# A change to a kernel

A Trainium2 kernel in raw Bass. Each change is traced through the code before it is run; then its result is given, and at the end why.

## The inputs

From the reference program:

~~~python
D_MODEL = 1024
BATCH = 1
SEQ = 256
DEPTH = 2
N_CONV_LAYERS = DEPTH // 2
N_MLA_LAYERS = DEPTH - N_CONV_LAYERS
CONV_WIDTH = 3
V_HEAD_DIM = 128
N_HEADS = D_MODEL // V_HEAD_DIM
QK_NOPE_DIM = 128
QK_ROPE_DIM = 64
KV_LORA_RANK = D_MODEL // 4
Q_LORA_RANK = 3 * D_MODEL // 8
D_FF = -(-8 * D_MODEL // (3 * 256)) * 256
ROPE_THETA = 10000.0
RMS_EPS = 1e-6
Q_BLOCK = 128
DEPTH_2 = 1
EPS = 1e-6
GRID_W = 64
D_MIX = D_MODEL
GLA_HEADS = 4
GLA_DK = 64
GLA_DV = 128
GLA_KEY_WIDTH = GLA_HEADS * GLA_DK
GLA_WIDTH = GLA_HEADS * GLA_DV
GLA_GATE_RANK = 16
GLA_GATE_NORM = 16.0
GLA_CHUNK = 64
ATT_HEADS = 8
ATT_KV_HEADS = 2
ATT_HEAD_DIM = 64
ATT_WIDTH = ATT_HEADS * ATT_HEAD_DIM
ATT_KV_WIDTH = ATT_KV_HEADS * ATT_HEAD_DIM
N_GROUPS = 8
EXPERTS_PER_GROUP = 8
N_EXPERTS = N_GROUPS * EXPERTS_PER_GROUP
TOP_K = 2
D_EXPERT = 512
MOE_BLOCK = 128
D_IN = 2336
_drawn_inputs = setup_inputs
def setup_inputs(seed=0):
    out = dict(first_inputs(seed))
    for name, value in second_inputs(seed + 1).items():
        if name != "x":
            out[name + "_2"] = value
    return out
def setup_inputs(seed=0):
    import zlib
    import numpy as np
    out = dict(_drawn_inputs(seed))
    spreads = {}
    factors = {'conv_ffn_norm_g': 3.571,
     'kv_norm_g': 6.471,
     'kv_latent_norm_g': 5.748,
     'mla_norm_g': 8.0,
     'mla_q_norm_g': 8.0,
     'mla_ffn_norm_g': 3.34,
     'gla_up_fwd_bias_2': 3.766,
     'gla_up_bwd_bias_2': 4.036,
     'gla_out_gain_2': 4.461,
     'q_norm_gain_2': 3.543,
     'k_norm_gain_2': 4.444,
     'att_out_gain_2': 4.831,
     'norm2_gain_2': 2.947,
     'b_group_2': 8.0,
     'b_expert_2': 7.219,
     'final_gain_2': 2.826}
    for name, (base, spread) in spreads.items():
        noise = np.random.default_rng([zlib.crc32(name.encode()), seed]).standard_normal(out[name].shape)
        drawn = base * np.exp(spread * noise) if base else spread * noise
        out[name] = __import__('jax').numpy.asarray(drawn.astype(out[name].dtype))
    for name, factor in factors.items():
        out[name] = (out[name] * factor).astype(out[name].dtype)
    return out
~~~

## The kernel

This version passes the check below. Parts that the changes do not touch are left out, as marked.

~~~python
import concourse.bass as bass
from concourse import mybir
import numpy as np
F32 = mybir.dt.float32
F32R = mybir.dt.float32r
I32 = mybir.dt.int32
U32 = mybir.dt.uint32
ALU = mybir.AluOpType
ACT = mybir.ActivationFunctionType
AX = mybir.AxisListType.X
P = 128
T = 256
TT = T // P
D = 1024
KD = D // P
EPS = 1e-6
DFF = 2816
JC = D // 256
JF = DFF // 256
# ... lines 20 to 32 left out
QUAD = P // CAP
BIG_NEG = -3.0e38
# ... lines 35 to 41 stand in the diff
U_CONV = 0
N_CONV = 4 * JC
U_FFN1 = U_CONV + N_CONV
N_FFN = 3 * JF
U_MLA = U_FFN1 + N_FFN
N_MLA = 14
U_FFN2 = U_MLA + N_MLA
U_WIN = U_FFN2 + N_FFN
N_WIN = 10
U_WOUT = U_WIN + N_WIN
U_MOE = U_WOUT + 4
# ... lines 53 to 55 left out
for _name, _n in (("conv_norm", 8), ("conv_w", 24), ("ffn1_norm", 8), ("kv_norm", 8), ("mla_norm", 8),
                  ("ffn2_norm", 8), ("norm1", 8), ("kv_latent", 2), ("q_norm", 3), ("att_out", 4),
                  ("up_f_bias", 2), ("up_b_bias", 2), ("gla_out", 1), ("final_norm", 8), ("norm2", 8)):
    ROWS[_name] = _at
    _at += _n
NROWS = _at
# ... lines 62 to 68 stand in the diff
NCONST = _at
N_EYE = CONST["iota"][0]
def shape_constants():
    c = np.zeros((P, NCONST), np.float32)
    def put(name, a):
        at, n = CONST[name]
        c[:, at:at + n] = a
    p = np.arange(P)
    put("ident", np.eye(P))
    put("iota", np.arange(64)[None, :] + 0 * p[:, None])
    put("before", p[:, None] < p[None, :])
    put("ones", 1.0)
    tri = np.where(p[None, :] <= p[:, None], 0.0, BIG_NEG)
    put("causal", np.concatenate([tri, np.zeros((P, P)), tri], axis=1))
# ... lines 83 to 89 stand in the diff
        row, col = (t // 64).astype(np.float32), (t % 64).astype(np.float32)
        ang = np.concatenate([row[:, None] * inv, col[:, None] * inv], axis=1).astype(np.float32)
        at = CONST["ax_cos"][0] + 32 * tt
        c[:, at:at + 32] = np.cos(ang)
        at = CONST["ax_sin"][0] + 32 * tt
        c[:, at:at + 32] = np.sin(ang)
    freq = np.float32(10000.0) ** (-np.arange(0, 64, 2, dtype=np.float32) / np.float32(64))
    put("freq", freq[None, :] + 0 * p[:, None])
    put("half", -0.5)
    return c
def program(nc, a, consts_d, out):
    sems, chained = {}, {}
    def s(name):
        name = chained.get(name, name)
        if name not in sems:
            sems[name] = nc.alloc_semaphore(name)
        return sems[name]
    stages = {}
    for kind, runs in (
# ... lines 109 to 122 left out
        base = 0
        for tag, n in runs:
            stages[f"{tag}_{kind}"] = (f"all_{kind}", base)
            base += n
    for sem, runs in (
# ... lines 128 to 130 left out
        base = 0
        for tag, n in runs:
            stages[tag], chained[tag] = (sem, base), sem
            base += n
    def mark(name, n):
        sem, base = stages.get(name, (name, 0))
        return s(sem), base + n
    def sb(name, shape, dt=F32):
# ... lines 139 to 152 stand in the diff
    assert nc.lookup_mloc(wr).addr + 4 * KD * (NG + NE) >= behind + 4 * D
# ... lines 154 to 167 stand in the diff
          for q, name in enumerate(("oT_hi", "oT_lo"))]
    def const(name):
        at, n = CONST[name]
        return cst[:, at:at + n]
    ident = const("ident")
    def col(name, i=0):
        return pcol[:, ROWS[name] + i:ROWS[name] + i + 1]
    def wk(at, n):
        assert at + n <= WORK
        return work[:, at:at + n]
    def bank(b, n=512, at=0):
        return ps[:, b, at:at + n]
    def num(u, i=None):
        return u if i is None else i * RAW + u
    def load(sp, u, unit, i=None):
        src, n = unit
        if u >= RAW:
            sp.wait_ge(s("raw_read"), num(u - RAW + 1, i))
        sp.dma_start(raw[:, u % RAW, 0:n], src).then_inc(s(f"raw_full{u % RAW}"), 16)
    def load_pair(sp, q, unit):
        if q < 2:
# ... lines 189 to 240 stand in the diff
        return pe.matmul(out_ap, stat_lo, mov_hi, start=False, stop=last, skip_group_check=True)
    def keep_busy(pe, n, b):
        for _ in range(n):
            pe.matmul(bank(b), zeros[:, :], zeros[:, None, :].broadcast_to([P, 4, P]), start=True, stop=True, skip_group_check=True)
    def by_channel(pe, u, out_bank, x, i=None, ready=None, halves=False):
        if halves:
            pe.wait_ge(s("first_lo"), 1)
        else:
            unit_ready(pe, u, i)
        hi, lo = weights(u, KD, 256)
        for f in range(2):
            for k in range(KD):
                if halves and f == 0 and k == KD // 2:
                    unit_ready(pe, u, i)
                if ready is not None and f == 0 and k % 2 == 0:
                    pe.wait_ge(*mark(ready, k // 2 + 1))
                last = passes(pe, bank(out_bank, T, f * T), hi[:, k, f * P:(f + 1) * P], lo[:, k, f * P:(f + 1) * P],
                              x[0][:, k, :], x[1][:, k, :], k == 0, k == KD - 1)
        last.then_inc(s("used"), 1)
    def by_token(pe, u, outs, x, chunks, k, c, n, first, last_unit, cols=None, i=None, between=None, ready=None, tiles=range(TT)):
        unit_ready(pe, u, i)
        hi, lo = weights(u, k, c)
        for tt in tiles:
            for part in range(len(outs[tt])):
                for q, ch in enumerate(chunks):
                    if ready is not None and tt == 0 and part == 0 and q % 2 == 0:
                        pe.wait_ge(*mark(ready, ch // 2 + 1))
                    cs = slice(part * n, part * n + n) if cols is None else cols
                    last = passes(pe, outs[tt][part], x[0][:, ch, tt * P:(tt + 1) * P], x[1][:, ch, tt * P:(tt + 1) * P],
                                  hi[:, q, cs], lo[:, q, cs], first and q == 0, last_unit and q == len(chunks) - 1)
                if between is not None and (tt, part) in ((0, 1), (1, 0)):
                    last.then_inc(s("all_acc"), 1)
                    if tt:
                        between()
# ... lines 275 to 280 stand in the diff
            pe.wait_ge(*mark(f"{prev}_h", 3))
        for tt in range(TT):
            for part in range(2):
                pe.matmul(ACC[tt][part][:, 0:P], zeros[:, :], zeros[:, :], start=True, stop=False, skip_group_check=True)
# ... lines 285 to 287 left out
        return a[name][bass.ds(q, 1)].rearrange("a p n -> p (a n)"), a[name].shape[2]
    def conv_unit(kind, j):
# ... lines 290 to 299 stand in the diff
            size[4 * j + q] = UNIT
    for u in range(U_FFN1, U_MLA):
        size[u] = UNIT
    for q, (_, n) in enumerate(mla_units):
        size[U_MLA + q] = n
    for u in range(U_FFN2, U_WIN):
        size[u] = UNIT
    for q, (_, n) in enumerate(win_units):
        size[U_WIN + q] = n
    for q in range(4):
        size[U_WOUT + q] = UNIT
    def ahead_hi(act, u):
        split_hi(act, u + SPLIT, size[u + SPLIT])
    def ahead_lo(dve, u):
        split_lo(dve, u + SPLIT, size[u + SPLIT])
    zeros = sb("zeros", [P, P], F32R)
    sel = sb("sel", [P, TT, P])
# ... lines 317 to 334 left out
        for tt in range(TT):
# ... lines 336 to 339 left out
        pool.tensor_tensor(small[:, 4 + tt:5 + tt], small[:, 2 + tt:3 + tt], const("half")[:, 0:1], ALU.pow).then_inc(s("all_rstd"), 1)
    def norm_pool(pool, tag):
        for tt in range(TT):
# ... lines 343 to 350 left out
        for tt in range(TT):
# ... lines 352 to 354 left out
        for tt in range(TT):
# ... lines 356 to 374 left out
    def add_sums(dve, units_done, prev, split=None):
        for q in range(3):
            if split is not None and q % 2 == 0:
                last = lo_half(dve, split, q // 2)
                if q:
                    last.then_inc(s("raw_read"), 1)
# ... lines 381 to 391 left out
    def both_rstd_pool(pool, tag, at=4):
        pool.wait_ge(*mark(f"{tag}_mean", 1))
        pool.tensor_tensor(small[:, at:at + 2], small[:, 2:4], const("half")[:, 0:1].broadcast_to([P, 2]), ALU.pow).then_inc(s("all_rstd"), 1)
# ... lines 395 to 397 left out
        for tt in range(TT):
# ... lines 399 to 402 left out
        for tt in range(TT):
# ... lines 404 to 410 left out
    def operand_act(act, tag, psum_tag, banks, gain, dst, first=0, at=0, also=None):
        for b, (pb, n) in enumerate(banks):
            act.wait_ge(*mark(psum_tag, at + b + 1))
            if also is not None:
                act.wait_ge(*mark(also, b + 1))
            for q in range(n):
                k = first + 2 * b + q
                last = act.activation(dst[0][:, k, :], bank(pb, T, q * T), ACT.Copy, scale=gain(2 * b + q))
            last.then_inc(s("all_hi"), 1)
    def operand_dve(dve, tag, banks, gain, dst, first=0):
        for b, (pb, n) in enumerate(banks):
            dve.wait_ge(*mark(f"{tag}_hi", b + 1))
            for q in range(n):
                k = first + 2 * b + q
                last = dve.scalar_tensor_tensor(dst[1][:, k, :], bank(pb, T, q * T), gain(2 * b + q),
                                                dst[0][:, k, :].bitcast(F32), ALU.mult, ALU.subtract)
            last.then_inc(s("all_lo"), 1)
    NORM_BANKS = [(0, 2), (1, 2), (2, 2), (3, 2)]
# ... lines 429 to 437 left out
    def parameter_columns(pe, part, b):
# ... lines 439 to 443 left out
        pe.transpose(bank(b, n), work[0:n, ROW_AT + P * part:ROW_AT + P * part + P], ident[0:n, 0:n]).then_inc(s("pcol_T"), 1)
# ... lines 445 to 481 left out
    def conv_act(act):
# ... lines 483 to 488 left out
        for j in range(JC):
            u = conv_first_unit(j)
            def a_hi():
                act.wait_ge(s("cv_y"), 2 * j + 2)
                if j >= 2:
                    act.wait_ge(s("used"), conv_out_unit(j - 2) + 1)
                act.activation(aT_hi[:, j % 2].rearrange("p f t -> p (f t)"), wk(CV + 2048, 512), ACT.Copy)\
                    .then_inc(s("cv_ahi"), 1)
# ... lines 497 to 499 left out
            act.activation(wk(CV, 512), bank(conv_bank(j, 0)), ACT.Copy).then_inc(s("cv_c"), 1)
            ahead_hi(act, u)
            ahead_hi(act, u + 1)
            if j == JC - 1:
                a_hi()
            ahead_hi(act, u + 2)
            if j < JC - 1:
                a_hi()
            if j:
# ... lines 509 to 516 stand in the diff
        dve.tensor_copy(pcol[:, 0:N_FIRST], bank(7, N_FIRST)).then_inc(s("pcol"), 1)
        first_lo(dve)
        dve.wait_ge(s("pcol"), 1)
        operand_dve(dve, "cvx", NORM_BANKS, lambda k: col("conv_norm", k), xT)
        for u in range(1, SPLIT):
            split_lo(dve, u, size[u])
        dve_step(dve, dve.memset(wk(CV + 512, 2 * ZP), 0.0))
        for j in range(JC):
# ... lines 525 to 527 left out
            w = [[col("conv_w", 8 * tap + 2 * j + f) for tap in range(3)] for f in range(2)]
# ... lines 529 to 532 left out
            def a_lo():
                dve.wait_ge(s("cv_ahi"), j + 1)
                dve.tensor_tensor(aT_lo[:, j % 2].rearrange("p f t -> p (f t)"), wk(CV + 2048, 512),
                                  aT_hi[:, j % 2].rearrange("p f t -> p (f t)").bitcast(F32), ALU.subtract)\
                    .then_inc(s("cv_alo"), 1)
# ... lines 538 to 554 left out
            if j == ROWS_AT:
# ... lines 556 to 558 left out
                gain = pcol[:, ROWS["norm1"]:ROWS["norm1"] + KD]
                dve.tensor_tensor(gain, gain, pcol[:, ROWS["final_norm"]:ROWS["final_norm"] + KD], ALU.mult).then_inc(s("norm1_gain"), 1)
            if j == JC - 1:
                a_lo()
            ahead_lo(dve, u + 2)
            if j < JC - 1:
                a_lo()
            if 0 < j < JC - 1:
                ahead_lo(dve, u + 3)
# ... lines 568 to 573 stand in the diff
        other_rows(pe, prev, t)
        def up(u, parity, i=None, ready=None):
            by_channel(pe, u, 2 * parity, xT, i, ready)
            if ready is not None:
                clear_acc(pe, prev)
                rstd_rows_pe(pe, t, RB_BANK)
            by_channel(pe, u + 1, 2 * parity + 1, xT, i)
            if ready is not None:
                pe.wait_ge(s("rb"), rb_turns[t])
        def down(u, slot_j, jj, i=None, last_block=False):
            pe.wait_ge(s(f"{t}_alo"), jj)
            last = by_token(pe, u, ACC, (aT_hi[:, slot_j], aT_lo[:, slot_j]), [0, 1], 2, D, 512, False, last_block, i=i,
                            between=first_rows(pe, t, after) if last_block else None)
            last.then_inc(s("used"), 1)
        up(base, 0, ready=f"{t}x_lo")
        with pe.Fori(0, (JF - 1) // 2) as i:
# ... lines 590 to 592 left out
        down(base + N_FFN - 1, (JF - 1) % 2, JF, last_block=True)
    def ffn_act(act, n, base, prev, gain):
        t = f"ffn{n}"
        squares_act(act, prev, t, 0)
        operand_act(act, f"{t}x", f"{t}_T", NORM_BANKS, gain, xT)
        squares_act(act, prev, t, 1)
        ahead_hi(act, base - 1)
        def gate(jj):
            act.wait_ge(s(f"{t}_g"), jj)
            act.activation(wk(FG, 512), wk(FG + 1024, 512), ACT.Silu).then_inc(s(f"{t}_silu"), 1)
        def a_hi(slot_j, jj, used, i=None):
            act.wait_ge(s(f"{t}_a"), jj)
            if used is not None:
                act.wait_ge(s("used"), num(used, i))
            act.activation(aT_hi[:, slot_j].rearrange("p f t -> p (f t)"), wk(FG + 512, 512), ACT.Copy)\
                .then_inc(s(f"{t}_ahi"), 1)
        ahead_hi(act, base)
# ... lines 610 to 623 stand in the diff
        operand_dve(dve, f"{t}x", NORM_BANKS, gain, xT)
        both_rstd_dve(dve, t)
        rstd_rows_dve(dve, t, 4)
        ahead_lo(dve, base - 1)
# ... lines 628 to 631 left out
        def gate(u, parity, jj0, i=None):
            dve.wait_ge(s("used"), num(u + 1, i))
            if jj0 is not None:
                dve.wait_ge(s(f"{t}_silu"), jj0)
            dve.tensor_tensor(two(wk(FG + 1024, 512)), two(bank(2 * parity)), rb2(2), ALU.mult).then_inc(s(f"{t}_g"), 1)
        def gated(u, parity, jj, jj0, i=None):
            dve.wait_ge(s("used"), num(u + 2, i))
            if jj0 is not None:
                dve.wait_ge(s(f"{t}_ahi"), jj0)
                dve.wait_ge(s(f"{t}_alo"), jj0)
            dve.tensor_tensor(two(wk(FG + 512, 512)), two(bank(2 * parity + 1)), rb2(2), ALU.mult).then_inc(s(f"{t}_u"), 1)
            dve.wait_ge(s(f"{t}_u"), jj)
            dve.wait_ge(s(f"{t}_silu"), jj)
            dve.tensor_tensor(wk(FG + 512, 512), wk(FG + 512, 512), wk(FG, 512), ALU.mult).then_inc(s(f"{t}_a"), 1)
        def a_lo(slot_j, jj):
            dve.wait_ge(s(f"{t}_ahi"), jj)
            dve.tensor_tensor(aT_lo[:, slot_j].rearrange("p f t -> p (f t)"), wk(FG + 512, 512),
                              aT_hi[:, slot_j].rearrange("p f t -> p (f t)").bitcast(F32), ALU.subtract)\
                .then_inc(s(f"{t}_alo"), 1)
        ahead_lo(dve, base)
# ... lines 652 to 666 stand in the diff
                                     small[:, first:first + count], 1.0 / width, EPS, ALU.mult, ALU.add)
        last.then_inc(s("all_mean"), 1)
# ... lines 669 to 678 left out
    CHL = (xT_hi, xT_lo)
# ... lines 680 to 688 left out
        for tt in range(TT):
# ... lines 690 to 716 left out
    def mla_pe(pe):
        u = U_MLA
        other_rows(pe, "ffn1", "mla")
        for q in range(2):
            by_token(pe, u + q, [[bank(4, QR)], [bank(5, QR)]], xS, range(4 * q, 4 * q + 4), 4, QR, QR,
                     q == 0, q == 1, ready="mlaq_lo").then_inc(s("used"), 1)
        def latents(q):
            by_token(pe, u + 2 + q, [[bank(6, 320)], [bank(7, 320)]], xT, range(4 * q, 4 * q + 4), 4, 320, 320,
                     q == 0, q == 1, ready="mlax_lo").then_inc(s("used"), 1)
# ... lines 726 to 820 left out
        for tt in range(TT):
# ... lines 822 to 829 left out
        for half in range(2):
# ... lines 831 to 853 left out
    def mla_act(act):
# ... lines 855 to 875 left out
        def queries_read(done, first, heads, b):
            act.wait_ge(*done)
            act.activation(wk(QN + T * first, T * heads), ps[:, b:b + heads // 2, :].rearrange("p b n -> p (b n)"), ACT.Copy).then_inc(s("qn_read"), 1)
        def keys_read(q, b):
            act.wait_ge(s("keys"), q + 1)
            act.activation(wk(KN + 1024 * q, 1024), ps[:, b:b + 2, :].rearrange("p b n -> p (b n)"), ACT.Copy).then_inc(s("kn_read"), 1)
        def rotated_read(half):
            act.wait_ge(s("qpe_T"), half + 1)
            act.activation(wk(QPT + 512 * half, 512), bank(half), ACT.Copy).then_inc(s("qpt"), 1)
        def head(t):
# ... lines 886 to 894 left out
            if 1 <= t <= HEADS:
# ... lines 896 to 899 left out
                act.activation(wk(PT + 384 * (v % 2), 384), bank(2, 384), ACT.Copy).then_inc(s("pt_read"), 1)
            if t >= 2:
                v = t - 2
                act.wait_ge(s("att"), v + 1)
                act.activation(xT_hi[:, v, :], bank(3, T, T * (v % 2)), ACT.Copy).then_inc(s("at_hi"), 1)
# ... lines 905 to 908 left out
        act.activation(wk(KPT, T), bank(3, T), ACT.Copy).then_inc(s("kpt"), 1)
# ... lines 910 to 912 left out
        for half in range(2):
# ... lines 914 to 931 left out
    def mla_dve(dve):
# ... lines 933 to 941 left out
        for tt in range(TT):
# ... lines 943 to 950 left out
        for tt in range(TT):
# ... lines 952 to 956 left out
        for tt in range(TT):
# ... lines 958 to 966 left out
        def values_read(unit, q):
            dve.wait_ge(s("used"), unit + 1)
# ... lines 969 to 1020 left out
    GROW = 9216
# ... lines 1022 to 1028 stand in the diff
        for tt in range(TT):
            dve.tensor_tensor(h[:, tt, :], h[:, tt, :], wk(GROW, D), ALU.mult).then_inc(s("gained"), 1)
# ... lines 1031 to 1035 left out
        for tt in range(TT):
            dve.tensor_scalar(h[:, tt, :], h[:, tt, :], small[:, 4 + tt:5 + tt], None, ALU.mult).then_inc(s("normed_h"), 1)
        dve.wait_ge(*mark("n1_rstd", 1))
        dve_step(dve, dve.tensor_tensor(small[:, SCALES:SCALES + 2], small[:, 24:26], small[:, 4:6], ALU.mult))
        rstd_rows_dve(dve, "n1", SCALES)
# ... lines 1041 to 1047 stand in the diff
            act.activation(wk(D * tt, D), h[:, tt, :], ACT.Square, accum_out=small[:, 6 + tt:7 + tt]).then_inc(s("all_ssq"), 1)
    def end1_pool(pool):
        both_rstd_pool(pool, "end1")
        pool.wait_ge(*mark("n1_mean", 1))
        pool.tensor_tensor(small[:, 24:26], small[:, 22:24], const("half")[:, 0:1].broadcast_to([P, 2]), ALU.pow).then_inc(s("all_rstd"), 1)
    GQ, GK, GV, SG, ZT, QK, AV = 2048, 2560, 3072, 4096, 5120, 5632, 6912
# ... lines 1054 to 1062 left out
    REF = (CH // 2 - 1, CH // 2)
    LAST = (CH - 1, 0)
# ... lines 1065 to 1075 stand in the diff
        unit_ready(pe, u + 3)
        hi, lo = weights(u + 3, KD, 160)
# ... lines 1078 to 1093 stand in the diff
        halves(8, 4, 0)
        pe.wait_ge(s("qk"), 1)
# ... lines 1096 to 1101 left out
        for tt in range(TT):
# ... lines 1103 to 1130 left out
        for odd in (1, 0):
# ... lines 1132 to 1146 left out
        for tt in range(TT):
# ... lines 1148 to 1167 left out
        for tt in range(TT):
# ... lines 1169 to 1175 left out
    def win_act(act):
# ... lines 1177 to 1181 left out
        for tt in range(TT):
# ... lines 1183 to 1202 left out
        for tt in range(TT):
# ... lines 1204 to 1209 left out
        act.activation(wk(KT, T), bank(2, T), ACT.Copy).then_inc(s("akt"), 1)
# ... lines 1211 to 1217 left out
        for tt in range(TT):
# ... lines 1219 to 1225 left out
        for at, first, n in parts:
# ... lines 1227 to 1229 left out
        for at, first, n in parts:
# ... lines 1231 to 1237 left out
    def rope_tabs_pool(pool):
        pool.wait_ge(s("rowp"), 16 * 4)
        for kind in range(2):
            even, odd = (rowp[:, 64 * kind:64 * kind + 64].rearrange("p (c e) -> p c e", e=2)[:, :, e] for e in range(2))
# ... lines 1242 to 1256 left out
        for tt in range(TT):
# ... lines 1258 to 1262 left out
        for tt in range(TT):
# ... lines 1264 to 1346 left out
    def gla_states_dve(dve):
# ... lines 1348 to 1351 left out
        for q in range(3):
            for d in range(2):
                n = q + 1 if d == 0 else 2 - q
                m = n - 1 if d == 0 else n + 1
                for r in range(2):
# ... lines 1357 to 1359 left out
                    else:
                        prev = wk(A[(5, 8)[d]] + 256 * (m - 1 if d == 0 else m) + DV * r, DV)
                        at = A[2] + 512 * d + T * r + CH * m + LAST[d]
                        last = dve.scalar_tensor_tensor(dst, prev, work[:, at:at + 1], added(d, m, r), ALU.mult, ALU.add)
# ... lines 1364 to 1366 left out
    def gla_sum_dve(dve):
        dve.wait_ge(*mark("past_read", 1))
        dve.wait_ge(*mark("own", 1))
        for tt in range(TT):
            for par in range(2):
                o = lambda v: v.rearrange("p (r q c) -> p r q c", q=2, c=DV)[:, :, par, :]
# ... lines 1373 to 1381 stand in the diff
    def gqa_pe(pe):
        def scores(t):
            c, par = slot(t)
            rows = slice(64 * par, 64 * par + 64)
            for tt in range(TT):
                last = pe.matmul(bank(t % 2, T, T * tt), xw(QT, 1024)[rows, T * c + P * tt:T * c + P * tt + P],
                                 work[rows, KT:KT + T], start=True, stop=True, skip_group_check=True)
            last.then_inc(s("ascores"), 1)
        def turned(v):
            if v:
                pe.wait_ge(s("apt_read"), v)
            for kk in range(TT):
                for tt in range(TT):
                    last = pe.transpose(bank(P_BANK, P, T * kk + P * tt), xw(PB2 + 512 * (v % 2) + T * tt + P * kk, P), ident)
# ... lines 1396 to 1461 left out
        for tt in range(TT):
# ... lines 1463 to 1465 left out
    def gqa_act(act):
        for t in range(AH + 1):
# ... lines 1468 to 1477 left out
            if t == 4:
                act.wait_ge(*mark("past", 1))
                act.activation(blk(0), ps[:, 6:8, :].rearrange("p b n -> p (b n)"), ACT.Copy).then_inc(s("past_read"), 1)
            if t >= 1:
# ... lines 1482 to 1485 left out
                act.activation(xw(PT2 + 512 * (v % 2), 512), bank(P_BANK), ACT.Copy).then_inc(s("apt_read"), 1)
            if t >= 7:
                pair_hi(act, t - 6)
            if t == 1:
                act.wait_ge(*mark("kl_T", 1))
                act.activation(blk(6), ps[:, 4:6, :].rearrange("p b n -> p (b n)"), ACT.Copy).then_inc(s("klt"), 1)
# ... lines 1492 to 1500 left out
        for tt in range(TT):
# ... lines 1502 to 1504 left out
    def gqa_dve(dve):
# ... lines 1506 to 1519 left out
        def gated(tt):
            dve.wait_ge(*mark("g_rstd", tt + 1))
            for q in range(4 * tt, 4 * tt + 4):
                last = dve.scalar_tensor_tensor(wk(OG + P * q, P), wk(OSUM + P * q, P), small[:, 80 + q:81 + q],
                                                wk(SG + P * q, P), ALU.mult, ALU.mult)
            last.then_inc(s("og"), 1)
# ... lines 1526 to 1549 left out
        for tt in range(TT):
# ... lines 1551 to 1571 left out
        for half, b in enumerate((3, 1)):
# ... lines 1573 to 1622 left out
        for tt in range(TT):
# ... lines 1624 to 1627 left out
        for tt in range(TT):
# ... lines 1629 to 1631 left out
    def router_dve(dve):
        def add_part(q):
# ... lines 1634 to 1636 left out
            else:
                dve.wait_ge(s("used"), U_MOE)
# ... lines 1639 to 1683 left out
        def gates(tt):
# ... lines 1685 to 1687 left out
            dve.tensor_tensor(at(30), at(17), at(16), ALU.subtract).then_inc(s("vdiff"), 1)
# ... lines 1689 to 1703 left out
    def by_tile(at, n=1):
# ... lines 1705 to 1713 left out
        for tt in range(TT):
            last = dve.tensor_scalar(wk(GATE + NE * tt, NE), wk(ONE + 128 * tt, NE), by_tile(36)[:, tt, :], None, ALU.mult)
        dve_step(dve, last)
        for tt in range(TT):
# ... lines 1718 to 1756 left out
    def expert_loop(eng, r, step):
        with eng.Fori(0, LOOPS) as i:
# ... lines 1759 to 1763 left out
    def slot_of(d):
        if place(d) == KEPT:
            return kept_slot[:, :, :]
# ... lines 1767 to 1779 stand in the diff
        return at.rearrange("p (s c) -> p s c", s=2)
    def landed(d):
# ... lines 1782 to 1791 left out
    def moe_sp(sp):
        def first_free(k):
            if k == 0:
                sp.wait_ge(s("raw_read"), U_WOUT)
            elif k == 2:
                sp.wait_ge(*mark("osum", 2))
            elif k in (3, 7):
                sp.wait_ge(s("used"), U_WOUT)
            elif k == 4:
                sp.wait_ge(*mark("on_T", 2))
            else:
                sp.wait_ge(s("used"), U_WOUT + 1 + (1, 5, 8, 6).index(k) if k < 9 else U_MOE)
# ... lines 1804 to 1820 left out
        def one_round(r):
# ... lines 1822 to 1845 left out
            for half, sem in ((0, landed(DOUBLES - 1)), (1, s("moe_last"))):
                sp.dma_start(slot_of(DOUBLES - 1)[:, half, :], a["moe_units"][DOUBLES - 1, :, UNIT * half:UNIT * half + UNIT]).then_inc(sem, 16)
# ... lines 1848 to 1967 left out
    def moe_act(act):
# ... lines 1969 to 1975 left out
        def gu_out(at, d, par):
            act.wait_ge(s("moe_read"), doubles_before(at, d + 2))
            act.activation(wk(GU, BLK), bank(par, BLK), ACT.Copy).then_inc(s("gu_read"), 1)
# ... lines 1979 to 1983 left out
        def y_out(at, d, par, b):
            act.wait_ge(s("moe_read"), doubles_before(at, d + 1))
            act.activation(wk(YS + BLK * par, BLK), bank(b, BLK), ACT.Copy).then_inc(s("y_out"), 1)
# ... lines 1987 to 2012 left out
        def last_out(done):
            act.wait_ge(s("moe_read"), done * DOUBLES)
            act.activation(wk(YS + BLK, BLK), bank(0, BLK), ACT.Copy).then_inc(s("y_out"), 1)
# ... lines 2016 to 2024 left out
        def column(at, e, tt, n=1):
# ... lines 2026 to 2088 left out
    def end_act(act, n):
        act.wait_ge(s("combined"), n + 1)
        for tt in range(TT):
            for part in range(2):
                if (tt, part) != (0, 0):
                    act.wait_ge(s("gained_out"), 1 if tt == 0 else 2)
                act.activation(part_of(wk(SQ[0] + D * tt, D), part), part_sums(tt, part), ACT.Square, scale=1.0 / 32,
                               accum_out=small[:, 2 * part + tt:2 * part + tt + 1]).then_inc(s("all_ssq"), 1)
        act.wait_ge(*mark("end_rstd", TT))
        act.activation(h[:, 1, HALF:D], h[:, 1, HALF:D], ACT.Copy, scale=small[:, 7:8]).then_inc(s("result_act"), 1)
# ... lines 2099 to 2101 left out
        for tt in range(TT):
            pool.wait_ge(*mark("end_mean", tt + 1))
            pool.tensor_tensor(small[:, 6 + tt:7 + tt], small[:, 4 + tt:5 + tt], const("half")[:, 0:1], ALU.pow).then_inc(s("all_rstd"), 1)
    def end_dve(dve, n):
        def gained(part):
            dve.tensor_tensor(part_of(h[:, 1, :], part), part_sums(1, part), part_of(frow[:, :], part), ALU.mult).then_inc(s("gained_out"), 1)
# ... lines 2108 to 2136 left out
    with nc.Block() as block:
        def load_rows(eng, names):
            for name, src in names:
# ... lines 2140 to 2144 left out
                eng.dma_start(work[row:row + v.shape[0], at:at + P], v).then_inc(s("first_params" if first else "params"), 16)
        @block.sync
        def _(sp):
# ... lines 2148 to 2150 left out
            sp.dma_start(raw[:, 0, 0:half], first[:, 0:half]).then_inc(s("first_half"), 16)
            sp.dma_start(raw[:, 0, half:UNIT], first[:, half:UNIT]).then_inc(s("raw_full0"), 16)
# ... lines 2153 to 2212 left out
                pool.tensor_tensor(small[:, N2 + tt:N2 + tt + 1], small[:, N2_MEAN + tt:N2_MEAN + tt + 1], const("half")[:, 0:1], ALU.pow)\
# ... lines 2214 to 2312 left out
~~~

## The check

Each version is built for the chip and then run in the instruction-level simulator with its race detector on. The run must end, and the outputs must be finite and agree with the reference within bounds. A version can fail by a data race, a semaphore race, a deadlock, NaN or inf, wrong values, a read of memory that it has not written, or a refusal by the build. The simulator fills memory that was never written with NaN and refuses most reads of bytes that still belong to an earlier tile.

## Change 1, to the kernel above

~~~diff
--- before.py
+++ after.py
@@ -35,7 +35,8 @@
 UNIT = 2048
 RAW = 6
 SPLIT = 3
-RING = RAW + 2 * SPLIT
+LINE = 16
+SPLIT_W = 2 * UNIT + LINE
 SCRATCH = 2048
 KEPT_AT = SCRATCH + 128
 RING_AT = KEPT_AT + 2 * UNIT * 4
@@ -62,7 +63,7 @@
 CONST = {}
 _at = 0
 for _name, _n in (("ident", 128), ("half", 2), ("iota", 64), ("before", 128), ("ones", 128), ("causal", 384),
-                  ("keep_f", 64), ("keep_b", 64), ("fold", 64), ("ax_cos", 64), ("ax_sin", 64),
+                  ("keep_f", 64), ("keep_b", 64), ("ax_cos", 64), ("ax_sin", 64),
                   ("freq", 32)):
     CONST[_name] = (_at, _n)
     _at += _n
@@ -83,7 +84,6 @@
     s, q = p[:, None] % 64, np.arange(64)[None, :]
     put("keep_f", s <= q)
     put("keep_b", s >= q)
-    put("fold", s == q)
     inv = np.float32(10000.0) ** (-np.arange(0, 32, 2, dtype=np.float32) / np.float32(32))
     for tt in range(TT):
         t = tt * P + p
@@ -139,14 +139,28 @@
         return nc.alloc_sbuf_tensor(name, shape, dt)
     kept_slot = sb("kept_slot", [P, 2, UNIT])
     assert nc.lookup_mloc(kept_slot).addr == KEPT_AT
-    ring = sb("ring", [P, RAW + 2 * SPLIT, UNIT])
-    raw = ring[:, 0:RAW, :]
-    w_split = nc.alloc_sbuf_tensor_at("w_split", [P, SPLIT, 2, UNIT], F32R, offset=RING_AT + RAW * UNIT * 4)
-    assert nc.lookup_mloc(ring).addr == RING_AT
-    w_pair = nc.alloc_sbuf_tensor_at("w_pair", [P, RING, UNIT], F32R, offset=RING_AT)
-    def pair_at(q):
-        return ((U_MOE + 2) % RAW, (U_MOE + 4) % RAW, RAW + 2 * (U_WOUT % SPLIT), RAW + 2 * ((U_WOUT + 1) % SPLIT))[q]
-    x_slots = sb("x_slots", [P, 4, UNIT])
+    raw = sb("raw", [P, RAW, UNIT])
+    split = sb("split", [P, SPLIT * SPLIT_W])
+    split_base = nc.lookup_mloc(split).addr
+    assert nc.lookup_mloc(raw).addr == RING_AT and split_base == RING_AT + 4 * RAW * UNIT
+    w_split = nc.alloc_sbuf_tensor_at("w_split", [P, SPLIT * SPLIT_W], F32R, offset=split_base)
+    w_raw = nc.alloc_sbuf_tensor_at("w_raw", [P, RAW, UNIT], F32R, offset=RING_AT)
+    def slot_start(v, odd):
+        line = (split_base + 4 * v * SPLIT_W) // 64 % 2
+        return v * SPLIT_W + LINE * (line != odd)
+    def part(u, half, at, n):
+        at += slot_start(u % SPLIT, still[u]) + UNIT * half
+        return w_split[:, at:at + n]
+    def whole_slot(v):
+        at = slot_start(v, 0)
+        return split[:, at:at + 2 * UNIT].rearrange("p (u n) -> p u n", u=2)
+    def pair_part(q, half):
+        if q < 2:
+            k = (U_MOE + 2 * (q + 1)) % RAW + half
+            return w_raw[:, k, :], raw[:, k, :]
+        v = (U_WOUT + q - 2) % SPLIT
+        at = slot_start(v, 0) + UNIT * half
+        return w_split[:, at:at + UNIT], split[:, at:at + UNIT]
     cst = sb("cst", [P, NCONST])
     wr = sb("wr", [P, KD, NG + NE])
     behind = -(-(nc.lookup_mloc(cst).addr + 4 * CONST["causal"][0]) // 32) * 32
@@ -154,14 +168,17 @@
     late_consts = nc.alloc_sbuf_tensor_at("late_consts", [P, D], F32, offset=behind)
     pcol = sb("pcol", [P, NROWS])
     h = sb("h", [P, TT, D])
-    at = nc.lookup_mloc(x_slots).addr
-    xT_hi, xT_lo, xS_hi, xS_lo = (nc.alloc_sbuf_tensor_at(name, [P, KD, T], F32R, offset=at + 4 * UNIT * q)
-                                  for q, name in enumerate(("xT_hi", "xT_lo", "xS_hi", "xS_lo")))
-    aT_hi = xS_hi[:, 0:4, :].rearrange("p (s f) t -> p s f t", s=2)
-    aT_lo = xS_lo[:, 0:4, :].rearrange("p (s f) t -> p s f t", s=2)
     small = sb("small", [P, 256])
     WORK = 14336
     work = sb("work", [P, WORK])
+    x_slots = sb("x_slots", [P, 4 * UNIT + LINE])
+    x_at = nc.lookup_mloc(x_slots).addr
+    xS_hi, xS_lo, xT_hi, xT_lo = (nc.alloc_sbuf_tensor_at(name, [P, KD, T], F32R, offset=x_at + 4 * UNIT * q)
+                                  for q, name in enumerate(("xS_hi", "xS_lo", "xT_hi", "xT_lo")))
+    xU_hi, xU_lo = (nc.alloc_sbuf_tensor_at(name, [P, KD, T], F32R, offset=x_at + 4 * (UNIT * q + LINE)) for q, name in ((2, "xU_hi"), (3, "xU_lo")))
+    assert x_at % 128 == 0 and nc.lookup_mloc(work).addr % 128 == 0
+    aT_hi = xS_hi[:, 0:4, :].rearrange("p (s f) t -> p s f t", s=2)
+    aT_lo = xS_lo[:, 0:4, :].rearrange("p (s f) t -> p s f t", s=2)
     ps = nc.alloc_psum_tensor("ps", [P, 8, 512], F32)
     OUT_AT = WORK - 2 * KD * T
     oT = [nc.alloc_sbuf_tensor_at(name, [P, KD, T], F32R, offset=nc.lookup_mloc(work).addr + 4 * (OUT_AT + KD * T * q))
@@ -189,52 +206,49 @@
             sp.wait_ge(s("raw_read"), U_WIN + (6, 8)[q])
         else:
             sp.wait_ge(s("used"), U_WIN + 6 + q)
-        sp.dma_start(ring[:, pair_at(q) + 1, :], unit[0]).then_inc(s(f"raw_full{(U_WOUT + q) % RAW}"), 16)
+        sp.dma_start(pair_part(q, 1)[1], unit[0]).then_inc(s(f"raw_full{(U_WOUT + q) % RAW}"), 16)
     def pair_hi(act, q):
         u = U_WOUT + q
         act.wait_ge(s(f"raw_full{u % RAW}"), 16 * (u // RAW + 1))
-        act.activation(w_pair[:, pair_at(q), :], ring[:, pair_at(q) + 1, :], ACT.Copy).then_inc(s("hi_done"), 1)
+        act.activation(pair_part(q, 0)[0], pair_part(q, 1)[1], ACT.Copy).then_inc(s("hi_done"), 1)
     def pair_lo(dve, q):
         dve.wait_ge(s("hi_done"), U_WOUT + q + 1)
-        dve.tensor_tensor(w_pair[:, pair_at(q) + 1, :], ring[:, pair_at(q) + 1, :], w_pair[:, pair_at(q), :].bitcast(F32), ALU.subtract)\
+        dve.tensor_tensor(pair_part(q, 1)[0], pair_part(q, 1)[1], pair_part(q, 0)[0].bitcast(F32), ALU.subtract)\
             .then_inc(s("raw_read"), 1)
     def split_hi(act, u, n, i=None):
         rev = u // RAW + 1
         act.wait_ge(s(f"raw_full{u % RAW}"), 16 * rev if i is None else i * 16 + 16 * rev)
         if u >= SPLIT:
             act.wait_ge(s("used"), num(u - SPLIT + 1, i))
-        act.activation(w_split[:, u % SPLIT, 0, 0:n], raw[:, u % RAW, 0:n], ACT.Copy).then_inc(s("hi_done"), 1)
+        act.activation(part(u, 0, 0, n), raw[:, u % RAW, 0:n], ACT.Copy).then_inc(s("hi_done"), 1)
     def split_lo(dve, u, n, i=None):
         dve.wait_ge(s("hi_done"), num(u + 1, i))
-        dve.tensor_tensor(w_split[:, u % SPLIT, 1, 0:n], raw[:, u % RAW, 0:n],
-                          w_split[:, u % SPLIT, 0, 0:n].bitcast(F32), ALU.subtract).then_inc(s("raw_read"), 1)
+        dve.tensor_tensor(part(u, 1, 0, n), raw[:, u % RAW, 0:n], part(u, 0, 0, n).bitcast(F32), ALU.subtract).then_inc(s("raw_read"), 1)
     def lo_half(dve, u, half):
         n = size[u] // 2
-        at = slice(n * half, n * half + n)
+        at = n * half
         dve.wait_ge(s("hi_done"), u + 1)
-        return dve.tensor_tensor(w_split[:, u % SPLIT, 1, at], raw[:, u % RAW, at], w_split[:, u % SPLIT, 0, at].bitcast(F32), ALU.subtract)
+        return dve.tensor_tensor(part(u, 1, at, n), raw[:, u % RAW, at:at + n], part(u, 0, at, n).bitcast(F32), ALU.subtract)
     def first_hi(act):
         half = UNIT // 2
         act.wait_ge(s("first_half"), 16)
-        act.activation(w_split[:, 0, 0, 0:half], raw[:, 0, 0:half], ACT.Copy).then_inc(s("first_hi"), 1)
+        act.activation(part(0, 0, 0, half), raw[:, 0, 0:half], ACT.Copy).then_inc(s("first_hi"), 1)
         act.wait_ge(s("raw_full0"), 16)
-        act.activation(w_split[:, 0, 0, half:UNIT], raw[:, 0, half:UNIT], ACT.Copy).then_inc(s("hi_done"), 1)
+        act.activation(part(0, 0, half, half), raw[:, 0, half:UNIT], ACT.Copy).then_inc(s("hi_done"), 1)
     def first_lo(dve):
         half = UNIT // 2
         dve.wait_ge(s("first_hi"), 1)
-        dve.tensor_tensor(w_split[:, 0, 1, 0:half], raw[:, 0, 0:half], w_split[:, 0, 0, 0:half].bitcast(F32), ALU.subtract)\
+        dve.tensor_tensor(part(0, 1, 0, half), raw[:, 0, 0:half], part(0, 0, 0, half).bitcast(F32), ALU.subtract)\
             .then_inc(s("first_lo"), 1)
         dve.wait_ge(s("hi_done"), 1)
-        dve.tensor_tensor(w_split[:, 0, 1, half:UNIT], raw[:, 0, half:UNIT], w_split[:, 0, 0, half:UNIT].bitcast(F32), ALU.subtract)\
+        dve.tensor_tensor(part(0, 1, half, half), raw[:, 0, half:UNIT], part(0, 0, half, half).bitcast(F32), ALU.subtract)\
             .then_inc(s("raw_read"), 1)
     def unit_ready(pe, u, i=None):
         pe.wait_ge(s("raw_read"), num(u + 1, i))
     def weights(u, k, c):
         if u >= U_WOUT:
-            return tuple(w_pair[:, pair_at(u - U_WOUT) + half, 0:k * c].rearrange("p (k c) -> p k c", k=k) for half in range(2))
-        v = u % SPLIT
-        return (w_split[:, v, 0, 0:k * c].rearrange("p (k c) -> p k c", k=k),
-                w_split[:, v, 1, 0:k * c].rearrange("p (k c) -> p k c", k=k))
+            return tuple(pair_part(u - U_WOUT, half)[0].rearrange("p (k c) -> p k c", k=k) for half in range(2))
+        return tuple(part(u, half, 0, k * c).rearrange("p (k c) -> p k c", k=k) for half in range(2))
     def passes(pe, out_ap, stat_hi, stat_lo, mov_hi, mov_lo, first, last):
         pe.matmul(out_ap, stat_hi, mov_hi, start=first, stop=False, skip_group_check=True)
         pe.matmul(out_ap, stat_hi, mov_lo, start=False, stop=False, skip_group_check=True)
@@ -275,6 +289,7 @@
         return last
     xT = (xT_hi, xT_lo)
     xS = (xS_hi, xS_lo)
+    xU = (xU_hi, xU_lo)
     ACC = [[bank(4), bank(5)], [bank(6), bank(7)]]
     def clear_acc(pe, prev=None):
         if prev is not None:
@@ -290,10 +305,25 @@
         return packed("conv_units", 4 * j + kind)
     def ffn_unit(n, kind, j):
         return packed(f"ffn{n}_units", j * 3 + kind)
+    def conv_out_unit(j):
+        return U_CONV + (4 * j + 6 if j < JC - 1 else N_CONV - 1)
     mla_units = [packed(name, q) for name, qs in (("dq_units", range(2)), ("dkv_units", range(2)), ("uq_first_units", [0]), ("uq_rope_units", [0]),
                                                   ("ukv_units", [0]), ("uq_last_units", range(2)), ("ukv_units", [1]), ("wo_units", range(4))) for q in qs]
     win_units = [packed("win_units", q) for q in range(3)] + [packed("win_gate_units", 0)] + [packed("win_units", q) for q in range(3, 9)]
     wout_units = [packed("wout_units", q) for q in range(4)]
+    still = [0] * U_MOE
+    for u in range(U_CONV, U_MLA):
+        still[u] = 1
+    for u in range(U_FFN2, U_WIN):
+        still[u] = 1
+    for j in range(JC):
+        still[conv_out_unit(j)] = 0
+    for base in (U_FFN1, U_FFN2):
+        still[base + N_FFN - 1] = 0
+        for j in range(1, JF):
+            still[base + 3 * j + 1] = 0
+    for q in (4, 7, 8):
+        still[U_MLA + q] = 1
     size = [0] * U_MOE
     for j in range(JC):
         for q in range(4):
@@ -509,8 +539,6 @@
                 ahead_hi(act, u + 3)
             if j == ROWS_AT:
                 rope_tables_act(act)
-    def conv_out_unit(j):
-        return U_CONV + (4 * j + 6 if j < JC - 1 else N_CONV - 1)
     def conv_dve(dve):
         norm_dve(dve, "cv")
         dve.wait_ge(s("pcol_T"), 1)
@@ -568,6 +596,7 @@
             if j == ROWS_AT:
                 rope_tables_dve(dve)
     FG = 4096
+    FFN_LOOPS = (JF - 3) // 2
     def ffn_pe(pe, n, base):
         t = f"ffn{n}"
         prev, after = (("cv", "mla"), ("mla", "n1"))[n - 1]
@@ -610,14 +639,17 @@
         ahead_hi(act, base + 1)
         gate(1)
         a_hi(0, 1, None)
-        with act.Fori(0, (JF - 1) // 2) as i:
+        def block(q, u, jj, i=None):
+            split_hi(act, u + SPLIT, size[u + SPLIT], i)
+            gate(jj)
+            a_hi((1 + q) % 2, jj, u, i)
+            split_hi(act, u + SPLIT + 1, size[u + SPLIT + 1], i)
+            split_hi(act, u + SPLIT + 2, size[u + SPLIT + 2], i)
+        with act.Fori(0, FFN_LOOPS) as i:
             for q in range(2):
-                u = base + 2 + 3 * q
-                split_hi(act, u + SPLIT, UNIT, i)
-                gate(i * 2 + (2 + q))
-                a_hi((1 + q) % 2, i * 2 + (2 + q), u, i)
-                split_hi(act, u + SPLIT + 1, UNIT, i)
-                split_hi(act, u + SPLIT + 2, size[u + SPLIT + 2], i)
+                block(q, base + 2 + 3 * q, i * 2 + (2 + q), i)
+        for q in range(2):
+            block(q, base + 2 + 3 * q + FFN_LOOPS * RAW, 2 * FFN_LOOPS + 2 + q)
     def ffn_dve(dve, n, base, gain, prev):
         t = f"ffn{n}"
         add_sums(dve, base, prev, base + 1)
@@ -652,15 +684,18 @@
         gate(base, 0, None)
         gated(base, 0, 1, None)
         a_lo(0, 1)
-        with dve.Fori(0, (JF - 1) // 2) as i:
+        def block(q, u, jj, i=None):
+            split_lo(dve, u + SPLIT - 1, size[u + SPLIT - 1], i)
+            gate(u, (1 + q) % 2, jj, i)
+            split_lo(dve, u + SPLIT, size[u + SPLIT], i)
+            gated(u, (1 + q) % 2, jj + 1, jj, i)
+            a_lo((1 + q) % 2, jj + 1)
+            split_lo(dve, u + SPLIT + 1, size[u + SPLIT + 1], i)
+        with dve.Fori(0, FFN_LOOPS) as i:
             for q in range(2):
-                u = base + 2 + 3 * q
-                split_lo(dve, u + SPLIT - 1, UNIT, i)
-                gate(u, (1 + q) % 2, i * 2 + (1 + q), i)
-                split_lo(dve, u + SPLIT, UNIT, i)
-                gated(u, (1 + q) % 2, i * 2 + (2 + q), i * 2 + (1 + q), i)
-                a_lo((1 + q) % 2, i * 2 + (2 + q))
-                split_lo(dve, u + SPLIT + 1, UNIT, i)
+                block(q, base + 2 + 3 * q, i * 2 + (1 + q), i)
+        for q in range(2):
+            block(q, base + 2 + 3 * q + FFN_LOOPS * RAW, 2 * FFN_LOOPS + 1 + q)
     def rstd_dve(dve, tag, groups, at, n):
         for first, count, width in groups:
             last = dve.tensor_scalar(small[:, at + first - groups[0][0]:at + first - groups[0][0] + count],
@@ -1022,7 +1057,7 @@
     SCALES = 26
     def end1_dve(dve):
         add_sums(dve, U_WIN, "ffn2", U_WIN + 1)
-        operand_dve(dve, "n1x", NORM_BANKS, lambda k: col("norm1", k), xT)
+        operand_dve(dve, "n1x", NORM_BANKS, lambda k: col("norm1", k), xU)
         dve.wait_ge(s("grow"), 16)
         dve.wait_ge(*mark("end1_ssq", 2))
         dve.tensor_scalar(small[:, 2:4], small[:, 0:2], 1.0 / D, EPS, ALU.mult, ALU.add).then_inc(s("all_mean"), 1)
@@ -1041,7 +1076,7 @@
     def end1_act(act):
         squares_act(act, "ffn2", "end1", 0)
         act.wait_ge(s("norm1_gain"), 1)
-        operand_act(act, "n1x", "n1_T", NORM_BANKS, lambda k: col("norm1", k), xT)
+        operand_act(act, "n1x", "n1_T", NORM_BANKS, lambda k: col("norm1", k), xU)
         squares_act(act, "ffn2", "end1", 1)
         for tt in range(TT):
             act.wait_ge(s("gained"), tt + 1)
@@ -1065,11 +1100,11 @@
     def win_pe(pe):
         u = U_WIN
         other_rows(pe, "ffn2", "n1")
-        by_token(pe, u, [[bank(7, 256, 256 * tt)] for tt in range(TT)], xT, range(KD), KD, 256, 256, True, True, ready="n1x_lo")\
+        by_token(pe, u, [[bank(7, 256, 256 * tt)] for tt in range(TT)], xU, range(KD), KD, 256, 256, True, True, ready="n1x_lo")\
             .then_inc(s("used"), 1)
         def halves(unit, b, q):
             outs = [[bank(b + tt, 256, 256 * q)] for tt in range(TT)]
-            by_token(pe, u + unit, outs, xT, range(KD), KD, 256, 256, True, True).then_inc(s("used"), 1)
+            by_token(pe, u + unit, outs, xU, range(KD), KD, 256, 256, True, True).then_inc(s("used"), 1)
         halves(1, 4, 0)
         rstd_rows_pe(pe, "n1", 0)
         halves(2, 4, 1)
@@ -1078,16 +1113,16 @@
         for z in range(2):
             for k in range(KD):
                 last = passes(pe, bank(6, T, T * z), hi[:, k, 16 * z:16 * z + P], lo[:, k, 16 * z:16 * z + P],
-                              xT_hi[:, k, :], xT_lo[:, k, :], k == 0, k == KD - 1)
+                              xU_hi[:, k, :], xU_lo[:, k, :], k == 0, k == KD - 1)
         last.then_inc(s("used"), 1)
-        by_channel(pe, u + 4, 2, xT)
+        by_channel(pe, u + 4, 2, xU)
         pe.wait_ge(*mark("zt", 1))
         for d in range(2):
             for r in range(2):
                 last = pe.matmul(bank(d, T, T * r), up[0:16, d, P * r:P * r + P], work[0:16, ZT + T * d:ZT + T * d + T],
                                  start=True, stop=True, skip_group_check=True)
         last.then_inc(s("logits"), 1)
-        by_channel(pe, u + 5, 3, xT)
+        by_channel(pe, u + 5, 3, xU)
         pe.wait_ge(*mark("qk_read", 1))
         halves(6, 6, 0)
         halves(7, 6, 1)
@@ -1373,9 +1408,9 @@
                 last = dve.tensor_tensor(o(wk(OSUM + 512 * tt, 512)), o(bank(4 + tt)),
                                          wk(A[0] + 512 * par + 256 * tt, 256).rearrange("p (r c) -> p r c", c=DV), ALU.add)
             last.then_inc(s("osum"), 1)
-    QT, KT, PB2, PT2, OA, ON = 4096, ZT, 5120, 6144, 7168, 4096
+    QT, KT, PB2, PT2, OA, ON = 0, ZT, 1024, 2048, 3072, 0
     def xw(at, n):
-        return x_slots[:, :, :].rearrange("p s n -> p (s n)")[:, at:at + n]
+        return x_slots[:, at:at + n]
     def slot(hd):
         return hd % 4, hd // 4
     P_BANK, O_BANK, OG_BANK, ON_BANK = 2, 3, 4, 0
@@ -1767,13 +1802,13 @@
         k = place(d) - (place(d) > KEPT)
         if k in (0, 1, 5):
             at = (U_MOE + 2 * (0, 1, 5).index(k)) % RAW
-            return ring[:, at:at + 2, :]
+            return raw[:, at:at + 2, :]
         if k in (2, 9):
             return wk(0 if k == 2 else OUT_AT, 2 * UNIT).rearrange("p (u n) -> p u n", u=2)
         if k in (3, 4):
-            return x_slots[:, 2:4, :] if k == 4 else x_slots[:, 0:2, :]
-        at = RAW + 2 * ((U_WOUT + 1 + k - 6) % SPLIT)
-        return ring[:, at:at + 2, :]
+            at = 0 if k == 4 else 2 * UNIT
+            return x_slots[:, at:at + 2 * UNIT].rearrange("p (u n) -> p u n", u=2)
+        return whole_slot((U_WOUT + 1 + k - 6) % SPLIT)
     APART_LOADS = 3
     def apart_chunk(k):
         at = (wk(XT2, D), wk(XT2 + D, D), frow[:, :], late_consts[:, :])[k]
~~~

### Trace

1. Hunks in order.
   - Constants: `RING` becomes `LINE = 16` and `SPLIT_W = 4112`; `fold` leaves the table and `shape_constants`.
   - Allocation: `ring` becomes `raw` plus `split`, with F32R aliases `w_split` and `w_raw`; `part`, `whole_slot` and `pair_part` are new. `work` now precedes `x_slots`, xS precedes xT, and `xU` is xT moved by 16 words.
   - Split, pair and `weights` helpers use the new addressing.
   - `still` is a per-unit flag; `conv_out_unit` moves up.
   - FFN loops on ACT and DVE run 4 register trips plus two static blocks.
   - end1 and win use `xU`. The gqa offsets and `slot_of` are rebased.

2. Do the slots stay inside `split`? RING_AT = 2048+128+16384 = 18560, and `split_base` = 18560+49152 = 67712, which is line 1058, even. A slot is 16448 bytes, or 257 lines, so slots 0, 1, 2 start on even, odd, even lines. `slot_start` adds 0 or 16 words. The furthest end is v*4112+16+4096 = (v+1)*4112. No slot touches its neighbour, and 3*4112 = 12336 words is the tensor.

3. Can a unit overwrite its predecessor when the shifts differ? Take u in slot 0 unshifted (lo at 2048..4096) and u+3 shifted (hi at 16..2064). The hi write touches 16 words of u's lo. `act.wait_ge(s("used"), num(u - SPLIT + 1, i))` holds it until u's last matmul. The Trainium skill states that MATMULs complete in program order, so all of u's reads are over. In the other direction the lo write of u+3 waits `hi_done` of u+3, which follows that same wait. Both overlaps are ordered.

4. Do ACT, DVE and PE agree on `still[u]` when a register adds 6i? ACT in the loop writes base+5, 6, 7, 8, 9, 10. The flags are 1, 1, 0, 1, 1, 0, because 7 and 10 are 3j+1. At i = 3 these become 23..28, flags 1, 1, 0, 1, 1, 0. DVE writes base+4..9, flags 0, 1, 1, 0, 1, 1; at i = 3 they are 22..27, the same pattern. The tail has u = base+26 and base+29. ACT writes 29, 30, 31 and 32, 33, 34 with their own flags. Unit 32 has flag 0, which a register loop would have got wrong; it is static here.

5. What of PE, whose Fori still makes 5 trips? Its body is left out. The printed calls around it are `up(base, 0)` (units 0 and 1) and `down(base + N_FFN - 1, ...)` (unit 32), so the five trips cover units 2..31, six per trip. Trip 4 covers 26..31, flags 1, 1, 0, 1, 1, 0, equal to those of 2..7. Unit 32, the exception, lies outside the loop and is static.

6. Tail counts. ACT: `jj` = 2*4+2+q = 10, 11, and the old fifth trip gave 4*2+2+q = 10, 11. `used` gets u = base+26+3q, the old value. `rev = u // RAW + 1` on the static u is 4 more than on the loop's u. DVE: `jj` = 9, 10, then `jj + 1` = 10, 11, the last being JF. Hi and lo sizes for unit U_MLA were UNIT and are now `size[...]`; the dq unit is 4 chunks of QR, as the PE reads. The two engines still treat every unit once.

7. Pairs: U_WOUT = 106, U_MOE = 110. q = 0 gives raw 4, 5; q = 1 gives raw 0, 1; q = 2 and 3 give slots 1 and 2. The q = 2 load waits `used` ≥ U_WIN+8 = 104. The last win unit in slot 1 is 103, finished at 104. For q = 3, unit 104 finishes at 105, the value waited for. `weights` dropped `0:k*c`; the DMA fills all 2048 words, as `size[U_WOUT + q] = UNIT` says, and a wout unit is a full one.

8. MoE slots: k = 6, 7, 8 give slots 2, 0, 1. Their waits are 110 (wout unit 3, slot 2), 106 (win unit 105, slot 0) and 109 (wout unit 2, slot 1). k = 0, 1, 5 give raw 2, 4, 0 with waits `raw_read` 106, `used` 107 and 108. These match the pairs' occupants.

9. x area: xS is words 0..4096, xT 4096..8192, xU 4112..8208, and the tensor has 8208. gqa's QT 0, PB2 1024, PT2 2048, OA 3072 fill 0..4096, the xS bytes as before. k = 4 takes that half after `on_T`. k = 3 takes 4096..8192 after `used` 106, when every win unit that reads xU is done. The halves swapped consistently.

10. Is xU written before it is read, and after xT is dead? `operand_act(... xU)` waits `n1_T`, whose transposes PE issues after FFN2; hi chunk 7 crosses into xT_lo's first words, dead by then. Every printed win read, including `xU_hi[:, k, :]` for the gate unit, uses xU and waits on `n1x_lo` through unit 0.

11. The alignment assertion, taking the allocator's rounding as 32 bytes, as `behind` does. `cst` is at 67712+49344 = 117056 and has 1122 words = 4488 bytes, so `wr` is at 121568 and ends at 123872. `pcol` has 102 columns if `ROWS` starts at 0 (left out): 408 bytes, so `h` is at 124288, `small` at 132480, `work` at 133504 = 128*1043. `x_slots` is at 190848 = 128*1491. The assertion holds on that reading.

12. Space. The new end of `x_slots` is 190848+32832 = 223680. The old layout had `cst` at 149632, `wr` 154400, `pcol` 156704, `h` 157120, `work` 166336, end 223680. Later tensors keep their addresses, so the total does not grow.

13. Removing `fold` slides `late_consts` further over `wr`. `behind` = 118880, its end 122976; `wr` ends at 123872, so the assertion passes. The overlap with `wr` was 1152 bytes (chunks 0 to 3) and is now 1408 bytes, reaching into chunk 4. Is the write ordered after chunk 4's reads? The wait is in left-out lines. The old overlap already needed all reads of chunks 0 to 3, for both token tiles; nothing printed shows a wait finer than the whole router. This stays the least certain place.

14. Names: `part` is now a program-level function. `by_token` and `clear_acc` use a local loop variable of that name and call only `weights` or `pe.matmul`. `add_sums` has a local `split` and calls `lo_half`, which reads neither. `conv_out_unit` is defined before the `still` loop. The F32R aliases are written by ACT and DVE as before.

15. Weighing: no printed line fails. The riskiest new access is the flag-dependent slot start under a register index, closed by `FFN_LOOPS = (JF - 3) // 2` keeping unit base+32 static. The remaining doubt is the wider `late_consts` overlap and the unseen allocator rounding. The forecast is a pass.

Verdict before the run: it passes the check (chance of passing: 84 in 100).

### Result

The version passed the check. It also gave the right result on a Trainium2 chip.

## Why change 1 passed

A near version read memory that it had not written, or went out of bounds:

~~~text
RuntimeError: Attempt to read data for sbuf tensor raw (id: 7) accessed memory that's potentially conflicting with
  - w_raw_50 (line 147, 
~~~

From that version to this one:

~~~diff
--- before.py
+++ after.py
@@ -214,5 +214,5 @@
     def pair_lo(dve, q):
         dve.wait_ge(s("hi_done"), U_WOUT + q + 1)
-        dve.tensor_tensor(pair_part(q, 1)[0], pair_part(q, 1)[1], pair_part(q, 0)[1], ALU.subtract)\
+        dve.tensor_tensor(pair_part(q, 1)[0], pair_part(q, 1)[1], pair_part(q, 0)[0].bitcast(F32), ALU.subtract)\
             .then_inc(s("raw_read"), 1)
     def split_hi(act, u, n, i=None):
@@ -597,4 +597,5 @@
                 rope_tables_dve(dve)
     FG = 4096
+    FFN_LOOPS = (JF - 3) // 2
     def ffn_pe(pe, n, base):
         t = f"ffn{n}"
@@ -639,12 +640,15 @@
         gate(1)
         a_hi(0, 1, None)
-        with act.Fori(0, (JF - 1) // 2) as i:
+        def block(q, u, jj, i=None):
+            split_hi(act, u + SPLIT, size[u + SPLIT], i)
+            gate(jj)
+            a_hi((1 + q) % 2, jj, u, i)
+            split_hi(act, u + SPLIT + 1, size[u + SPLIT + 1], i)
+            split_hi(act, u + SPLIT + 2, size[u + SPLIT + 2], i)
+        with act.Fori(0, FFN_LOOPS) as i:
             for q in range(2):
-                u = base + 2 + 3 * q
-                split_hi(act, u + SPLIT, UNIT, i)
-                gate(i * 2 + (2 + q))
-                a_hi((1 + q) % 2, i * 2 + (2 + q), u, i)
-                split_hi(act, u + SPLIT + 1, UNIT, i)
-                split_hi(act, u + SPLIT + 2, size[u + SPLIT + 2], i)
+                block(q, base + 2 + 3 * q, i * 2 + (2 + q), i)
+        for q in range(2):
+            block(q, base + 2 + 3 * q + FFN_LOOPS * RAW, 2 * FFN_LOOPS + 2 + q)
     def ffn_dve(dve, n, base, gain, prev):
         t = f"ffn{n}"
@@ -681,13 +685,16 @@
         gated(base, 0, 1, None)
         a_lo(0, 1)
-        with dve.Fori(0, (JF - 1) // 2) as i:
+        def block(q, u, jj, i=None):
+            split_lo(dve, u + SPLIT - 1, size[u + SPLIT - 1], i)
+            gate(u, (1 + q) % 2, jj, i)
+            split_lo(dve, u + SPLIT, size[u + SPLIT], i)
+            gated(u, (1 + q) % 2, jj + 1, jj, i)
+            a_lo((1 + q) % 2, jj + 1)
+            split_lo(dve, u + SPLIT + 1, size[u + SPLIT + 1], i)
+        with dve.Fori(0, FFN_LOOPS) as i:
             for q in range(2):
-                u = base + 2 + 3 * q
-                split_lo(dve, u + SPLIT - 1, UNIT, i)
-                gate(u, (1 + q) % 2, i * 2 + (1 + q), i)
-                split_lo(dve, u + SPLIT, UNIT, i)
-                gated(u, (1 + q) % 2, i * 2 + (2 + q), i * 2 + (1 + q), i)
-                a_lo((1 + q) % 2, i * 2 + (2 + q))
-                split_lo(dve, u + SPLIT + 1, UNIT, i)
+                block(q, base + 2 + 3 * q, i * 2 + (1 + q), i)
+        for q in range(2):
+            block(q, base + 2 + 3 * q + FFN_LOOPS * RAW, 2 * FFN_LOOPS + 1 + q)
     def rstd_dve(dve, tag, groups, at, n):
         for first, count, width in groups:
~~~

The easiest places to break were which name each byte is accessed under and which slot start each engine computes. `pair_hi` writes the hi half through `pair_part(q, 0)[0]`, which for q < 2 is `w_raw`. The passing `pair_lo` reads it back as `pair_part(q, 0)[0].bitcast(F32)`, the same name. The near version read `pair_part(q, 0)[1]`, a view of `raw` over the same bytes. The message fits: a read of tensor `raw` conflicting with `w_raw_50`. The message is cut off before the instruction, but `pair_lo` is the only line in the diff whose read moves from the name `raw` to the name `w_raw`; that it was at q = 0 is likely. The rule comes from the message: the simulator refuses most reads through one tensor name of bytes last written through another. The `hi_done` wait orders the two, so the chip would likely read the right bytes; not run.

The near version held a second fault that this message does not show. Its five register trips take the flags of base+8 and base+9 (both 1) for base+32 and base+33, whose `still` is 0 and which PE reads statically. ACT and DVE would fill a start 16 words away from the one PE reads: wrong values. `FFN_LOOPS = (JF - 3) // 2` gives 4 trips, and the static blocks give each remaining unit its own flag.

The trace in hindsight. The forecast was right. Steps 4 to 6 close the loop risk, but base+33 (flag 0, against base+9's 1) needed the static tail too; they name only unit 32. No step tests the name under which `pair_lo` reads the hi half, the near version's reported fault; step 14 says only "as before". Step 14 is false in "calls `lo_half`, which reads neither": `lo_half` calls `part(u, 1, at, n)`. It is harmless, since that resolves to the program-level function. Step 14 is also false in "call only `weights` or `pe.matmul`": `by_token` also calls `unit_ready`, `passes` and `mark`, and `clear_acc` calls `mark`. This too is harmless, since a local `part` in the caller does not change the name that a callee resolves. The recounted addresses, 1122 constants, 102 columns, and 1152 and 1408 bytes of overlap hold. Steps 5, 10, 11 and 13 rested partly on left-out lines. The result settles the alignment assertion and shows no fault from the wider `late_consts` overlap.

To carry over. When a change adds a second tensor name over the same bytes, check each read against the name of the last writer. When a slot's start depends on a per-unit flag, compare the flags of every register trip, including the units after the loop's phase, with those the reader uses.
